# A change to a kernel

A Trainium2 kernel in raw Bass. Each change is traced through the code before it is run; then its result is given, and at the end why.

## The inputs

From the reference program:

~~~python
D_MODEL = 1024
BATCH = 1
SEQ = 256
DEPTH = 2
GRID_W = 64
WIN_H_MAX = 8
WIN_W = 16
COL_BLOCK = 16
COL_SLAB = 32
NA_HEADS = 8
NA_HEAD_DIM = 64
NA_WIDTH = NA_HEADS * NA_HEAD_DIM
GLA_HEADS = 4
GLA_DK = 64
GLA_DV = 128
GLA_QK_WIDTH = GLA_HEADS * GLA_DK
GLA_V_WIDTH = GLA_HEADS * GLA_DV
GLA_GATE_RANK = 16
GLA_TAU = 16.0
GLA_CHUNK = 64
MIX_WIDTH = NA_WIDTH + GLA_V_WIDTH
IN_SPLITS = (NA_WIDTH, NA_WIDTH, NA_WIDTH,
             GLA_QK_WIDTH, GLA_QK_WIDTH,
             GLA_V_WIDTH, GLA_V_WIDTH,
             GLA_GATE_RANK, GLA_GATE_RANK)
IN_WIDTH = sum(IN_SPLITS)
D_FF = 2816
EPS = 1e-6
NEG_INF = -1e30
D_MIX = D_MODEL
HEAD_DIM = 64
FOX_WIDTH = D_MIX // 4
DIL_WIDTH = D_MIX // 4
HGRN_WIDTH = D_MIX // 2
FOX_HEADS = FOX_WIDTH // HEAD_DIM
DIL_HEADS = DIL_WIDTH // HEAD_DIM
HGRN_EXPAND = 128
HGRN_HEADS = HGRN_WIDTH // HGRN_EXPAND
HGRN_VDIM = HGRN_WIDTH // HGRN_HEADS
HGRN_FDIM = HGRN_HEADS * HGRN_EXPAND
HGRN_CHUNK = 64
Q_BLOCK = 128
def setup_inputs(seed=0):
    out = dict(first_inputs(seed))
    for name, value in second_inputs(seed + 1).items():
        if name != "x":
            out[name + "_2"] = value
    return out
def setup_inputs(seed=0):
    import zlib
    import numpy as np
    out = dict(_drawn_inputs(seed))
    spreads = {}
    factors = {'ffn1_norm': 3.252,
     'na_gain': 2.78,
     'b_gate_f': 3.546,
     'b_gate_b': 3.711,
     'gla_gain': 5.325,
     'ffn2_norm': 5.462,
     'ffn1_norm_2': 4.959,
     'mix_norm_2': 3.894,
     'hgrn_lower_bounds_2': 33.114,
     'hgrn_out_norm_2': 27.297,
     'ffn2_norm_2': 5.774,
     'final_norm_2': 8.327}
    for name, (base, spread) in spreads.items():
        noise = np.random.default_rng([zlib.crc32(name.encode()), seed]).standard_normal(out[name].shape)
        drawn = base * np.exp(spread * noise) if base else spread * noise
        out[name] = jnp.asarray(drawn.astype(out[name].dtype))
    for name, factor in factors.items():
        out[name] = (out[name] * factor).astype(out[name].dtype)
    return out
~~~

## The kernel

This version passes the check below. Parts that the changes do not touch are left out, as marked.

~~~python
import numpy as np
import concourse.bass as bass
from concourse import mybir
from contextlib import ExitStack
F32 = mybir.dt.float32
F32R = mybir.dt.float32r
BF16 = mybir.dt.bfloat16
I32 = mybir.dt.int32
U8 = mybir.dt.uint8
ALU = mybir.AluOpType
ACT = mybir.ActivationFunctionType
AX = mybir.AxisListType
P = 128
T = 256
D = 1024
KC = D // P
FF = 2816
GROUPS = FF // 256
LAYERS = 2
UNIT = 2048
SLOTS, RAW = 3, 5
EPS = 1e-6
NEG = -1e30
EXP_LN_SET, SIGMOID_SET = 6, 2
MIX1 = ["gq", "gk", "nq0", "nk0", "nvA", "nvB", "nq1", "nk1", "gvA", "gvB", "gr0", "gr1"]
MIX2 = ["hf0", "hf1", "hq0", "hq1", "fq", "fk", "fvA", "fvB", "dq", "dk", "hgA", "hgB", "hiA", "hiB"]
MIX = [MIX1, MIX2]
# ... lines 28 to 33 stand in the diff
RECURRENCE_AFTER = [10, 13]
UNITS_OUT = 4
LAST_ORDER = (0, 2, 1, 3)
ROWS = [[0, 1, 2, 3], [0, 2, 3, 1]]
ITEMS = [4, 8]
LATE_ITEM = 6
EXP_LATER = [(4, 6, 7, 8), (6,)]
ACT_ITEMS = 6
ALL_GROUPS = [(b, L, j, g) for b in range(2) for L in range(LAYERS) for j in range(2) for g in range(GROUPS)]
EXCHANGED = [at for at in ALL_GROUPS if 0 < at[3] < GROUPS - 1 and at != (0, 0, 0, 1)]
TURNED = [at for at in ALL_GROUPS if at not in EXCHANGED]
FFN_UNITS = 3 * GROUPS
# ... lines 46 to 49 left out
def col_source(b, name):
    if b == 0:
        base = {"nq": 0, "nk": 512, "nv": 1024, "gq": 1536, "gk": 1792, "gv": 2048, "gr": 2560}
    else:
        base = {"fq": 0, "fk": 256, "fv": 512, "dq": 772, "dk": 1028, "dv": 1284,
                "hq": 1540, "hf": 2052, "hi": 2564, "hg": 3076}
    return base[name[:2]] + (256 * int(name[2]) if name[2:] in ("0", "1") else 0)
# ... lines 57 to 59 left out
def build(nc, stream, xt, params, final_gain, code_w, gate_w, forget_w, rpb,
          lower, positions, forget_bias, c_square, c_level, c_col, c_att, c_freq, c_sel, c_reset, spill, out):
    ctx = ExitStack()
    with ctx:
# ... lines 64 to 92 left out
        diag = sb("diag", [P, 64])
# ... lines 94 to 125 left out
        decay_A = part(7168, 2, 4, T)
        pT = part(9216, 2, 512)
        codes, cw = part(9216, T), part(9216 + T, KC, 32)
        qk1, qks1 = part(10240, 2, 2, T), part(11264, 2, 2, T)
        qk2, qks2 = part(10240, 2, 4, T), part(12288, 2, 4, T)
        gw = part(12288, 512)
        sig_tmp = [qk1.rearrange("p a b t -> p (a b) t"), decay_A[:, 0, :, :]]
        na_sq = qks1.rearrange("p a b t -> p (a b) t")
        bias_t, bias_rows = part(12800, 8, 2, P), part(1024, 8, 133)
        slab = [part(at, 512) for at in (12288, 14848, 15360, 4608)]
        att_mask = part(14336, 4 * P)
        tri, dilated = att_mask[:, 0:P], [att_mask[:, P:2 * P], att_mask[:, 2 * P:4 * P]]
        fox_bias = [part(14848, 4, P), h[:, 4:8, :]]
        rotated, rotating = part(3072, 2, 2, T), part(0, 2, 4, T)[:, :, 2:4, :]
        fw = part(9216 + T, KC, 36)
        fc = part(15360, 2, T)[0:36]
        fc_st = act_lo[1][0:36, 0, :]
        nat = part(6144, 2, 512)
        osq, ors = sb("osq", [P, 2, 4]), sb("ors", [P, 2, 4])
        sel, sel_st = sb("sel", [36, 4]), sb("sel_st", [36, 4], F32R)
        near = sb("near", [P, 2, 4, 64])
        banks = ctx.enter_context(nc.psum_tensor("bank", [P, 8, 512], F32))
# ... lines 148 to 153 stand in the diff
        table_loaded, raw_half = sem("table_loaded"), sem("raw_half")
        first_hi, first_lo = sem("first_hi"), sem("first_lo")
        y_ready, y_gained, y_scaled = sem("y_ready"), sem("y_gained"), sem("y_scaled")
        consts_loaded, small_loaded, bias_loaded = sem("consts_loaded"), sem("small_loaded"), sem("bias_loaded")
        mask2_loaded = sem("mask2_loaded")
        raw_ready = [sem(f"raw_ready{s}") for s in range(RAW)]
        hi_done, lo_done, used = sem("hi_done"), sem("lo_done"), sem("used")
        x_in = [sem(f"x_in{i}") for i in range(4)]
        tile_ready, a_ready, at_ready = sem("tile_ready"), sem("a_ready"), sem("at_ready")
        act_out, act_back, act_turned = sem("act_out"), sem("act_back"), sem("act_turned")
        ahi_ready, alo_ready = sem("ahi_ready"), sem("alo_ready")
# ... lines 165 to 171 left out
        d_ready, e_ready, qks_ready, span_ready, span_copied = sem("d_ready"), sem("e_ready"), sem("qks_ready"), sem("span_ready"), sem("span_copied")
# ... lines 173 to 193 left out
        def ffn_use(b, L, j, kind, g):
            if kind == "down":
                off = 3 * g + 4 if g < GROUPS - 1 else FFN_UNITS - 1
            else:
                off = (3 * g - 1 if g else 0) + (kind == "back")
# ... lines 199 to 202 left out
            return 7 * b + 3 * L + j
        def last_row(nn):
            b, L, j = nn // 6, nn // 3 % 2, nn % 3
            return mix_use(b, L, len(MIX[b]) + UNITS_OUT - 1) if j == 1 else ffn_use(b, L, j // 2, "down", GROUPS - 1)
        def plain_no(b, L, i):
            return 8 * LAYERS * b + 8 * L + sum(not is_pair(name) for name in MIX[b][:i + 1])
        def pair_no(b, L, i, t):
            return (4 * L, 4 * LAYERS + 6 * L)[b] + 2 * sum(name[2:] == "B" for name in MIX[b][:i]) + t + 1
        def mix_no(b, L, r):
            return 4 * L + r + 1 if b == 0 else 4 * LAYERS + 2 * L + r
        def ffn_no(b, L, j, g):
# ... lines 214 to 219 stand in the diff
            return 2 * b + L
        def item_no(b, L, i):
            return ITEMS[0] * (LAYERS * b + L * (b == 0)) + ITEMS[1] * L * b + i
        def small_no(b, L):
            return 32 * (L + 1) if b == 0 else 32 * LAYERS + 48 * (L + 1)
        def gain(b, L, col, k):
            at = PCOLS[col][0] + k
            return par_all[:, 2 * b + L, at:at + 1]
        def turn_gain(b, L, j, k):
            if (b, L, j) == (1, 0, 0):
                return entry_gain[:, k:k + 1]
# ... lines 231 to 238 left out
        def turned_head(b, hd):
            return PX[hd][:, T:2 * T] if hd < 2 else PB[b][:, (hd - 2) * T:(hd - 1) * T]
        def turn_bank(b, item):
            return PB[0] if b == 1 and item >= LATE_ITEM else PD[2]
        def head_bank(b, item):
            return PB[1] if b == 1 and item >= LATE_ITEM else PD[3]
        block = ctx.enter_context(nc.Block())
        @block.sync
        def _(sp):
# ... lines 248 to 263 left out
            for dst, src in later:
                sp.dma_start(dst, src).then_inc(table_loaded, 16)
# ... lines 266 to 271 left out
            def shift(L):
                sp.wait_ge(evicted, plain_no(1, L, MIX2.index("dk")))
                for at in (0, 64):
                    for to, start in ((at, at + 8), (at + 8, at)):
                        sp.dma_start(rotated[to:to + 8, :, :, :], rotating[start:start + 8, :, :, :]).then_inc(rot_moved, 16)
# ... lines 277 to 302 left out
        def _(pool):
# ... lines 304 to 307 left out
            def const(dst, src):
                pool.dma_start(dst, src).then_inc(consts_loaded, 16)
# ... lines 310 to 319 left out
            for L in range(LAYERS):
# ... lines 321 to 326 left out
                for b2 in range(2):
                    for row in range(4):
                        src = bass.AP(tensor=rpb.tensor, offset=rpb.offset + L * 8 * 465 + (4 + row) * 31 - 8 * (b2 + 1),
                                      ap=[[1, 16], [465, 8], [1, 133]])
                        pool.dma_start(bias_rows[64 * b2 + row:64 * b2 + 64:4, :, :], src).then_inc(bias_loaded, 16)
                pool.wait_ge(bias_loaded, 128 * (L + 1))
                for hd in range(8):
                    for J in range(2):
                        base = bias_rows[:, hd, 8 * (1 - J):]
                        windows = bass.AP(tensor=base.tensor, offset=base.offset, ap=[base.ap[0], [31, 4], [1, 32]])
                        pool.tensor_tensor(bias_t[:, hd, J, :].rearrange("p (r c) -> p r c", r=4), windows,
# ... lines 338 to 349 left out
        def _(pe):
# ... lines 351 to 358 left out
            def column_unit(dst, u, between=None):
                hi, lo = ready(u)
                for c in range(2):
                    for k in range(KC):
                        w = slice(k * 256 + c * P, k * 256 + (c + 1) * P)
# ... lines 364 to 371 left out
            def gate_up(banks, u, t, kk, k):
                tok = slice(t * P, (t + 1) * P)
                return wide(banks[t][:, :], h_hi[:, k, tok], h_lo[:, k, tok], slice(kk * 512, kk * 512 + 512), u, k == 0, k == KC - 1)
            def row(u, i, kk, a_hi, a_lo, start, stop):
                t, half = i % 2, i // 2
                tok = slice(t * P, (t + 1) * P)
                return wide(PD[i][:, :], a_hi[:, kk, tok], a_lo[:, kk, tok], slice(kk * D + half * 512, kk * D + half * 512 + 512), u, start, stop)
# ... lines 379 to 408 left out
            def spin(source, n):
                for _ in range(n):
                    mm(PD[3][:, 0:P], source, source, start=True, stop=True)
# ... lines 412 to 420 left out
            def first_terms(banks, u, term, kk, k):
                for t in range(2):
                    tok = slice(t * P, (t + 1) * P)
                    a, w = ((h_hi, w_hi), (h_lo, w_hi), (h_hi, w_lo))[term]
                    last = mm(banks[t][:, :], a[:, k, tok], w[u][:, kk * 512:kk * 512 + 512], start=(k == 0 and term == 0), stop=(k == KC - 1 and term == 2))
# ... lines 426 to 428 left out
            def first_front(banks, nn, v):
                for half in range(2):
                    two = (2 * half, 2 * half + 1)
                    pe.wait_ge(hhi_ready, 4 * nn + half + 1)
                    for kk in two:
                        pe.wait_ge((first_hi, half_hi, hi_done, hi_done)[kk], 1)
                        first_terms(banks, 0, 0, kk, kk)
# ... lines 436 to 440 left out
                    for kk in two:
                        first_terms(banks, 0, 1, kk, kk)
                    for kk in two:
                        pe.wait_ge((first_lo, half_lo, lo_done, lo_done)[kk], 1)
                        last = first_terms(banks, 0, 2, kk, kk)
                return last
            def first_back(banks, nn):
                for half in range(2):
# ... lines 449 to 451 left out
                    for kk in two:
                        first_terms(banks, 1, 0, kk, kk + 4)
                    pe.wait_ge(hlo_ready, 4 * nn + half + 3)
                    for kk in two:
                        first_terms(banks, 1, 1, kk, kk + 4)
                    pe.wait_ge((half_lo, lo_done)[half], 2)
                    for kk in two:
                        last = first_terms(banks, 1, 2, kk, kk + 4)
                return last
            def ffn(b, L, j):
                nn = norm_no(b, L, 2 * j)
                v = x_no(b, L, 2 * j)
                def front(banks, g):
# ... lines 465 to 469 left out
                    if u == 0:
                        first_front(banks, nn, v).then_inc(used, 1)
                        return
                    for kk in range(4):
                        if g == 0 and kk % 2 == 0:
                            pe.wait_ge(hlo_ready, 4 * nn + kk // 2 + 1)
                        for t in range(2):
                            last = gate_up(banks, u, t, kk, kk)
# ... lines 478 to 481 left out
                def back(banks, g):
                    u = ffn_use(b, L, j, "back", g)
                    if u == 1:
                        first_back(banks, nn).then_inc(used, 1)
                        return
                    ready(u)
                    for t in range(2):
                        for kk in range(4):
                            if g == 0 and t == 0 and kk % 2 == 0:
                                pe.wait_ge(hlo_ready, 4 * nn + 2 + kk // 2 + 1)
                            last = gate_up(banks, u, t, kk, kk + 4)
# ... lines 493 to 502 left out
                        pe.wait_ge(a_ready, 2 * ffn_no(b, L, j, 0) + 2)
                    row_unit(ffn_use(b, L, j, "down", g), act_hi[g % 2], act_lo[g % 2], g == 0, between)
                front(PD, 0)
                back(PD, 0)
                for g in range(1, GROUPS):
                    front(PB, g)
                    if (b, L, j, g - 1) in TURNED:
                        turn_act(g - 1)
                    back(PB, g)
                    down(g - 1, {(0, 3): lambda: turn_act(GROUPS - 1)} if g == GROUPS - 1 else {})
                pe.wait_ge(alo_ready, ffn_no(b, L, j, GROUPS - 1) + 1)
                following = x_no(b, L, 1) if j == 0 else x_no(b, L, 3) if (b, L) != (1, LAYERS - 1) else None
# ... lines 515 to 522 stand in the diff
                return ap.rearrange("p (n two m) -> p n two m", two=2, m=m)[:, :, 1, :]
            def quarters(b, kind):
                halves = (0,) if b == 1 and kind == 32 else (0, 1)
                if b == 0:
                    return [(2 * pair + e, 2 * n2 + n, q) for pair in range(2) for n2 in range(2) for n in range(2) for q in halves for e in range(2)]
                return [(hd, 2 * n2 + n, q) for hd in range(4) for n2 in range(2) for n in range(2) for q in halves]
            def span_step(b, L, t):
# ... lines 530 to 538 stand in the diff
                            rows, ch = head_rows(b, hd)
                            o, at = far_place(b, j, hd)
                            last = mm(PD[o][:, at:at + P], src[rows, 1, ch, j * P:(j + 1) * P], src[rows, 0, ch, (1 - j) * P:(2 - j) * P],
                                      start=True, stop=True)
# ... lines 543 to 549 stand in the diff
                        if b == 1 and kind < 32:
                            to, queries = upper(to, kind), upper(queries, kind)
                        last = mm(to, keys_of, queries, start=True, stop=True)
                else:
                    for pair in range(2):
                        for n2 in range(2):
# ... lines 556 to 562 stand in the diff
                last.then_inc(span_ready, 1)
            def recurrence_out(b, L):
                pe.wait_ge(span_copied, len(STEPS) * (layer_no(b, L) + 1))
                pe.wait_ge(near_copied, layer_no(b, L) + 1)
                if b == 0:
                    pe.wait_ge(far_copied, L + 1)
                pe.wait_ge(pair_evicted, pair_no(b, L, (9, 13)[b], 1))
                for t in range(2):
                    tok = slice(t * P, (t + 1) * P)
                    for hd in range(4):
                        cols = slice(hd * P, (hd + 1) * P)
                        tiles = range(1 if b == 1 and t == 0 else 2)
                        for s in tiles:
                            last = mm((PD, PB)[b][t][:, cols], decay_A[:, s, hd, tok], rv[:, s, cols], start=(s == 0), stop=(s == tiles[-1]))
                    last.then_inc(o_ready, 1)
            def recurrence_turns(b, L):
# ... lines 579 to 583 left out
                if b == 0:
                    pe.wait_ge(evicted, plain_no(b, L, RECURRENCE_AFTER[b]))
                for hd in range(4):
                    for t in range(2):
                        last = nc.tensor.transpose(turned_head(b, hd)[:, t * P:(t + 1) * P], nat[:, t, hd * P:(hd + 1) * P], ident)
                    if hd % 2:
                        last.then_inc(o_turned, 1)
            def slab_scores(L, i):
# ... lines 592 to 596 left out
                for j in range(4):
                    for e in range(2):
                        rows = slice(64 * e, 64 * e + 64)
                        slab_keys = ak[rows, i, :].rearrange("p (r c) -> p r c", c=64)[:, :, SLAB_COLUMN[j]:SLAB_COLUMN[j] + 32]
                        last = mm(PX[e][64 * (j % 2):64 * (j % 2) + 64, (j // 2) * P:(j // 2 + 1) * P], aq[rows, i, 64 * (3 - j):64 * (4 - j)],
                                  slab_keys, start=True, stop=True)
                last.then_inc(score_ready, 1)
            def slab_heads(L, i):
# ... lines 605 to 611 left out
                for j in range(4):
                    for e in range(2):
                        at = (2 * e + j // 2) * P + 64 * (j % 2)
                        last = mm(PD[3][64 * e:64 * e + 64, 64 * (3 - j):64 * (4 - j)], slab[j][:, i * P + 64 * e:i * P + 64 * e + 64],
                                  pT[:, i % 2, at:at + 64], start=True, stop=True)
                last.then_inc(head_ready, 1)
            def scores(b, L, i):
# ... lines 619 to 632 left out
                q = slice(tile * P, (tile + 1) * P)
                for e in range(2):
                    rows = slice(64 * e, 64 * e + 64)
                    n = keys(b, tile)
                    last = mm(PX[e][:, 0:n], aq[rows, hp, q], ak[rows, hp, 0:n], start=True, stop=True)
                last.then_inc(score_ready, 1)
            def forget_rows(L):
                pe.wait_ge(forget_ready, L + 1)
                for hd in range(4):
                    last = mm(PX[hd // 2][:, (hd % 2) * T:(hd % 2 + 1) * T], sel_st[:, hd:hd + 1].to_broadcast((36, P)), fc_st,
# ... lines 643 to 673 left out
            def entry_unit(b, L):
                nn, v, u = norm_no(b, L, 1), x_no(b, L, 1), mix_use(b, L, 0)
                rows, width = ((64, 64), (100, CODES_ST))[b]
                hi, lo = ready(u)
                pe.wait_ge(code_split, 2 * (layer_no(b, L) + 1))
                for k in range(KC):
                    if k % 2 == 0:
                        pe.wait_ge(hlo_ready, 4 * nn + k // 2 + 1)
                        for kk in (k, k + 1):
                            w = slice(kk * width, kk * width + rows)
                            code = products(PD[0][0:rows, 0:T], [(code_st[:, w], h_hi[:, kk, :]), (code_st[:, w], h_lo[:, kk, :])], kk == 0, kk == KC - 1)
                        if k == KC - 2:
                            code.then_inc(code_ready, 1)
                    for c in range(2):
                        w = slice(k * 256 + c * P, k * 256 + (c + 1) * P)
                        last = products(PD[1 + c][:, 0:T], [(hi[:, w], h_hi[:, k, :]), (hi[:, w], h_lo[:, k, :]), (lo[:, w], h_hi[:, k, :])],
# ... lines 690 to 693 left out
                    if k == 5:
                        pe.wait_ge(rms_ready, v + 1)
                        for t in range(2):
                            made = mm(PD[3][:, t * P:(t + 1) * P], rms[:, t:t + 1].to_broadcast((P, P)), ident, start=True, stop=True)
# ... lines 698 to 708 left out
            def pair_unit(b, L, i):
# ... lines 710 to 712 left out
                for t in range(2):
                    if not back:
                        wait_bank(b, L, i, t)
                    tok = slice(t * P, (t + 1) * P)
                    for kk in range(4):
                        k = kk + 4 * back
                        last = wide(PB[t][:, :], h_hi[:, k, tok], h_lo[:, k, tok], slice(kk * 512, kk * 512 + 512), u, k == 0, k == KC - 1)
# ... lines 720 to 722 left out
            def code_gates(L):
                pe.wait_ge(code_copied, L + 1)
                pe.wait_ge(small_loaded, small_no(0, L))
                for c in (0, 2, 1, 3):
                    rows = slice(32 * (c // 2), 32 * (c // 2) + 32)
                    last = mm(PD[3 * (c // 2)][:, (c % 2) * T:(c % 2 + 1) * T], gw[rows, c * P:(c + 1) * P], codes[rows, :],
                              start=True, stop=True)
                last.then_inc(z_ready, 1)
            def norm_sums(L):
                pe.wait_ge(nsum, L + 1)
                mm(PX[0][:, 0:T], ones, na_sq[:, 0, :], start=True, stop=True).then_inc(nms, 1)
            def slot(b, L, i):
                item, turned = ITEM_AFTER[b].get(i), TURN_AFTER[b].get(i)
                far = b == 0 and SPAN_AFTER[b].get(i) == 8
                if far:
# ... lines 738 to 745 stand in the diff
                    heads(b, L, turned)
                if i == RECURRENCE_AFTER[b]:
                    recurrence_out(b, L)
                    if b == 0:
                        norm_sums(L)
            def mixing(b, L):
                nunits = len(MIX[b])
                pe.wait_ge(level_ready, 1)
                entry_unit(b, L)
                if b == 0:
                    code_gates(L)
                for i in range(1, nunits):
                    if is_pair(MIX[b][i]):
                        pair_unit(b, L, i)
                    else:
                        wait_bank(b, L, i, i % 2)
                        column_unit(PB[i % 2], mix_use(b, L, i), (lambda: recurrence_turns(b, L)) if b == 1 and i == RECURRENCE_AFTER[b] + 1 else None)
# ... lines 763 to 765 left out
                for r in range(UNITS_OUT):
# ... lines 767 to 770 left out
                    if r < UNITS_OUT - 1:
# ... lines 772 to 775 left out
                        if TURN_AFTER[b].get(nunits + r) == 7:
# ... lines 777 to 789 left out
        def _(act):
# ... lines 791 to 798 left out
            def half_high(u, half):
                act.wait_ge(raw_ready[u], 16)
                cols = slice(half * UNIT // 2, (half + 1) * UNIT // 2)
# ... lines 802 to 828 left out
            def rsqrt(dst, src, scale):
                fn(dst, src, ACT.Ln, bias=eps[:, :], scale=scale)
                act.drain()
                return fn(dst, dst, ACT.Exp, scale=-0.5)
            def ffn(b, L, j):
                v = x_no(b, L, 2 * j)
                def use_of(kind, g):
                    return ffn_use(b, L, j, kind, g)
                def gates(g):
                    if g >= 1:
                        act.wait_ge(alo_ready, ffn_no(b, L, j, g))
                    for t in range(2):
# ... lines 841 to 844 left out
                        src = (PD if g == 0 else PB)[t][:, 0:256]
                        fn(gate_s[:, t, :], src, ACT.Sigmoid, scale=rms[:, t:t + 1]).then_inc(sig_done, 1)
                def act_high(g):
                    if (b, L, j, g) in TURNED:
                        act.wait_ge(at_ready, TURNED.index((b, L, j, g)) + 1)
                        src = PT[:, :]
                    else:
                        act.wait_ge(act_turned, spill_no(b, L, j, g) + 1)
                        src = act_t
                    fn(act_hi[g % 2][:, :, :].rearrange("p a b -> p (a b)"), src, ACT.Copy).then_inc(ahi_ready, 1)
# ... lines 855 to 860 left out
                else:
                    turned_hi(b, L, 2 * j, [0])
                    act.wait_ge(raw_half, 16)
                    for q in range(2):
                        cols = slice(q * UNIT // 4, (q + 1) * UNIT // 4)
# ... lines 866 to 909 left out
            def evict_pair(b, L, i, t):
                kind = MIX[b][i][:2]
                dst = {"gv": rv, "hi": rv, "nv": av, "fv": av, "hg": rg_tok}[kind]
# ... lines 913 to 916 left out
                if kind == "hg":
# ... lines 918 to 925 left out
            def gate_half(L, half):
                two = slice(2 * half, 2 * half + 2)
                act.wait_ge(z_ready, L + 1)
                for c in (2 * half, 2 * half + 1):
                    fn(dec[:, c, :], PD[3 * half][:, (c % 2) * T:(c % 2 + 1) * T], ACT.Identity, bias=gain(0, L, "bias", c))
                act.drain()
                softplus(qks1.rearrange("p a b t -> p (a b) t")[:, two, :], dec[:, two, :])
# ... lines 933 to 940 left out
            def span_exp(b, L, t):
                act.wait_ge(d_ready, (len(STEPS) - 1) * layer_no(b, L) + t)
                fn(dec[:, :, :], dec[:, :, :], ACT.Exp, scale=(1 / 16, 1.0)[b]).then_inc(e_ready, 1)
            def span_copy(b, L, t):
                assert STEPS[t] == 64
                act.wait_ge(span_ready, len(STEPS) * layer_no(b, L) + t + 1)
                for n in range(2 - b):
                    rows = slice(64 * n, 64 * n + 64)
                    for o in range(2):
                        base = decay_A[rows, 0, o, 64 - 64 * n:T]
                        dst = bass.AP(tensor=base.tensor, offset=base.offset, ap=[base.ap[0], [4 * T + P, 2], [2 * T, 2], [1, 64]])
                        ins = fn(dst, PD[o][rows, 0:T].rearrange("p (j h t) -> p j h t", j=2, h=2), ACT.Copy)
                ins.then_inc(span_copied, 1)
            def far_place(o):
                base = decay_A[:, 0, o, P:T]
                return bass.AP(tensor=base.tensor, offset=base.offset, ap=[base.ap[0], [4 * T - P, 2], [2 * T, 2], [1, P]])
            def far_copy(L):
                act.wait_ge(span_ready, len(STEPS) * layer_no(0, L) + 9)
                fn(far_place(1), PD[1][:, :].rearrange("p (j h t) -> p j h t", j=2, h=2), ACT.Copy).then_inc(far_copied, 1)
            def recurrence_rs(b, L):
                lno = layer_no(b, L)
                for t in range(2):
                    act.wait_ge(o_ready, 2 * lno + t + 1)
                    for hd in range(4):
                        fn(cum[:, hd, t * P:(t + 1) * P], (PD, PB)[b][t][:, hd * P:(hd + 1) * P], ACT.Square, accum_out=osq[:, t, hd:hd + 1])
# ... lines 966 to 970 left out
            def mixing(b, L):
# ... lines 972 to 984 left out
                fn(rs[:, :], PD[3][:, 0:T], ACT.Copy).then_inc(rs_ready, 1)
# ... lines 986 to 988 left out
                def softmax(i):
# ... lines 990 to 993 left out
                    for e in range(groups):
                        if b == 0:
                            act.wait_ge(part_masked, 4 * no + e + 1)
                        at = slice(e * 512 // groups, e * 512 // groups + n)
# ... lines 998 to 1006 left out
                def copy_pt(i):
# ... lines 1008 to 1011 left out
                    dst, src = (a.rearrange("p (e k) -> p e k", e=2)[:, :, 0:keys(b, i % 2)] for a in (pT[:, i % 2, :], turn_bank(b, i)[:, :]))
                    fn(dst, src, ACT.Copy).then_inc(pt_copied, 1)
# ... lines 1014 to 1032 left out
                def half_sigmoid(i):
                    half = i - (nunits - 2)
                    pair = slice(2 * half, 2 * half + 2)
# ... lines 1036 to 1039 left out
                for i in range(nunits + UNITS_OUT - 1):
                    r = i - nunits
                    name = MIX[b][i] if i < nunits else ""
                    item, turned, t = ITEM_AFTER[b].get(i), TURN_AFTER[b].get(i), SPAN_AFTER[b].get(i, 99)
                    late = i > RECURRENCE_AFTER[b]
# ... lines 1045 to 1058 left out
                    if i - 1 in EXP_LATER[b]:
                        span_exp(b, L, SPAN_AFTER[b][i - 1] + 2)
                    if b == 1 and r == 0:
                        split_mixed(2)
                    if t == 7:
                        span_copy(b, L, t)
                    if b == 1 and i == 1:
                        softplus(dec[:, :, :], qk2[:, 1, :, :], 2 * L + 1)
                    if b == 0 and i == RECURRENCE_AFTER[b]:
# ... lines 1068 to 1075 left out
                    if b == 1 and i == 1:
                        act.wait_ge(z_less, L + 1)
                        for c in range(4):
                            fn(qks2[:, 0, c, :], dec[:, c, :], ACT.Abs, bias=lb_all[:, L, 3, c:c + 1])
                        act.drain()
                        fn(qks2[:, 0, :, :], qks2[:, 0, :, :], ACT.Exp, scale=-1.0)
                        act.drain()
                        fn(qks2[:, 0, :, :], qks2[:, 0, :, :], ACT.Ln, bias=1.0).then_inc(rg_done, 1)
                        for c in range(4):
                            ins = fn(qk2[:, 1, c, :], qk2[:, 1, c, :], ACT.Exp, bias=lb_all[:, L, 1, c:c + 1])
                        ins.then_inc(z_exp, 1)
                    if b == 1 and i in (1, 2):
                        pair = slice(2 * (i - 1), 2 * i)
                        act.wait_ge(evicted, plain_no(b, L, i + 1))
                        fn(sig_tmp[1][:, pair, :], qk2[:, 0, pair, :], ACT.Exp, scale=-1.0)
# ... lines 1091 to 1094 left out
                    if turned is not None and not (b == 0 and i == RECURRENCE_AFTER[b]):
# ... lines 1096 to 1102 left out
                    if b == 0 and i == RECURRENCE_AFTER[b]:
                        act.wait_ge(nms, L + 1)
                        rsqrt(na_sq[:, 1, :], PX[0][:, 0:T], 1.0 / 512).then_inc(nrs, 1)
                    if i == RECURRENCE_AFTER[b]:
                        recurrence_rs(b, L)
                    if b == 0 and i == RECURRENCE_AFTER[b]:
# ... lines 1109 to 1115 left out
                    if i + 1 in SPAN_AFTER[b] and SPAN_AFTER[b][i + 1] == 0:
                        span_exp(b, L, 1)
                    if t + 2 < len(STEPS) and i not in EXP_LATER[b]:
# ... lines 1119 to 1167 left out
        def _(dve):
# ... lines 1169 to 1177 left out
            def half_low(u, half):
                cols = slice(half * UNIT // 2, (half + 1) * UNIT // 2)
# ... lines 1180 to 1184 left out
            def update(nn, scale, pieces):
                for i in pieces:
# ... lines 1187 to 1190 left out
                    stt(piece(x, i), PD[i][:, :], scale, piece(x, i), ALU.mult, ALU.add).then_inc(x_ready, 1)
# ... lines 1192 to 1203 left out
            def ffn(b, L, j):
                nn = norm_no(b, L, 2 * j)
                at = x_no(b, L, 2 * j)
                def use_of(kind, g):
                    return ffn_use(b, L, j, kind, g)
                def gated(g):
                    no = ffn_no(b, L, j, g)
                    banks = PD if g == 0 else PB
                    for t in range(2):
                        dve.wait_ge(sig_done, 2 * no + t + 1)
                        stt(gate_s[:, t, :], banks[t][:, 0:256], rms[:, t:t + 1], gate_s[:, t, :], ALU.mult, ALU.mult)
# ... lines 1215 to 1217 left out
                        stt(act[:, t, :], banks[t][:, 256:512], rms[:, t:t + 1], gate_s[:, t, :], ALU.mult, ALU.mult).then_inc(a_ready, 1)
# ... lines 1219 to 1245 left out
                else:
                    turned_lo(b, L, 2 * j, [0])
                    for q in range(2):
                        cols = slice(q * UNIT // 4, (q + 1) * UNIT // 4)
# ... lines 1250 to 1301 left out
            def span_decay(b, L, t):
                m = STEPS[t]
# ... lines 1304 to 1327 left out
                    add(chunk(fq, 3), chunk(fx, 3), ft[:, :, 2:3])
                    less(chunk(fk, 1), ft[:, :, 1:2], chunk(fx, 1))
                    ins = less(chunk(fk, 0), ft[:, :, 4:5], chunk(fx, 0))
                    if b == 0:
                        less(chunk(fq, 1), bt[:, :, 1:2], chunk(bx, 1))
                        less(chunk(fq, 0), bt[:, :, 4:5], chunk(bx, 0))
                        v.tensor_copy(chunk(fk, 2), chunk(bx, 2))
                        ins = add(chunk(fk, 3), chunk(bx, 3), bt[:, :, 2:3])
                ins.then_inc(d_ready, 1)
            def span_scale(b, L, t):
                if t == 0:
                    dve.drain().then_inc(qks_ready, 1)
# ... lines 1340 to 1346 stand in the diff
                    tt(halves(qks2[:, 0, :, :], m)[1], halves(qk2[:, 0, :, :], m)[1], halves(dec[:, :, :], m)[1], ALU.mult)
                    tt(halves(qks2[:, 1, :, :], m)[0], halves(qk2[:, 1, :, :], m)[0], halves(dec[:, :, :], m)[0], ALU.mult)\
                        .then_inc(qks_ready, 1)
            def span_copy(b, L, t):
                kind = STEPS[t]
                dve.wait_ge(span_ready, len(STEPS) * layer_no(b, L) + t + 1)
                if kind == 64:
                    return
                if kind == 128:
                    if b == 0:
                        base = decay_A[:, 0, 0, P:T]
                        dst = bass.AP(tensor=base.tensor, offset=base.offset, ap=[base.ap[0], [4 * T - P, 2], [2 * T, 2], [1, P]])
                        ins = v.tensor_copy(dst, PD[0][:, :].rearrange("p (j h t) -> p j h t", j=2, h=2))
                    else:
                        ins = v.tensor_copy(decay_A[:, 0, :, P:T], PD[0][:, :].rearrange("p (h t) -> p h t", h=4))
# ... lines 1362 to 1368 stand in the diff
                    mask = level[:, 1, MASKED.index(kind), None, :].to_broadcast((P, 4, 64))
                    for o in range(2):
                        to, mk, fr = (a.rearrange("p k (n two m) -> p k n two m", two=2, m=kind)[:, :, :, 1, :] for a in (dst[:, o], mask, src[:, o]))
                        ins = v.copy_predicated(to, mk, fr)
                else:
                    ins = v.copy_predicated(dst, wide(level[:, b, MASKED.index(kind), None, None, :], P, 2, 4, 64), src)
                ins.then_inc(span_copied, 1)
                dve.drain()
            def near_copy(b, L):
                for n in range(2):
                    rows = slice(64 * n, 64 * n + 64)
                    base = decay_A[rows, 0, 0, 64 * n:T]
                    dst = bass.AP(tensor=base.tensor, offset=base.offset, ap=[base.ap[0], [4 * T + P, 2], [T, 4], [1, 64]])
                    ins = v.tensor_copy(dst, near[rows, :, :, :])
                ins.then_inc(near_copied, 1)
            def scans(src, dst, next_use=None):
                for c in range(4):
                    if c == 2 and next_use is not None:
                        split(next_use)
                    v.tensor_tensor_scan(dst[:, c, :], reset[:, :], src[:, c, :], 0.0, ALU.mult, ALU.add)
# ... lines 1389 to 1394 left out
            def gate_sums(L):
                tmp = qks1.rearrange("p a b t -> p (a b) t")
                for half in range(2):
                    two = slice(2 * half, 2 * half + 2)
# ... lines 1399 to 1406 left out
            def forget_sums(L):
# ... lines 1408 to 1411 left out
                v.tensor_copy(z, PD[0][0:36, 0:T])
                dve.drain()
                tt(z, z, PD[0][64:100, 0:T], ALU.add)
# ... lines 1415 to 1428 left out
            def fox_tables(L):
                dve.wait_ge(rows_ready, L + 1)
                for i in range(2):
                    two = slice(2 * i, 2 * i + 2)
                    rows = PX[i][:, :].rearrange("p (h k) -> p h k", h=2)
                    v.tensor_copy(fox_bias[1][:, two, 0:P], rows[:, :, 0:P])
                    tt(fox_bias[0][:, two, :], rows[:, :, 0:P], wide(tri[:, None, :], P, 2, P), ALU.add)
                    tt(fox_bias[1][:, two, P:T], rows[:, :, P:T], wide(tri[:, None, :], P, 2, P), ALU.add)
                dve.drain().then_inc(fox_ready, 1)
            def evict(b, L, i):
                name = MIX[b][i]
                kind, half = name[:2], int(name[2]) if len(name) > 2 else 0
                dve.wait_ge(used, mix_use(b, L, i) + 1)
                src = banks[:, 3:5, 0:T] if i == 0 else PB[i % 2][:, :].rearrange("p (c t) -> p c t", c=2)
                pair = slice(2 * half, 2 * half + 2)
                if kind == "nq":
                    for c in range(2):
                        dst = aq[:, 2 * half + c, :]
                        rev = bass.AP(tensor=dst.tensor, offset=dst.offset + T - 1, ap=[dst.ap[0], [-1, 4], [-4, 64]])
                        ins = stt(rev, src[:, c, :].rearrange("p (r c) -> p r c", c=64), 0.125, rs[:, :].rearrange("p (r c) -> p r c", c=64),
# ... lines 1449 to 1451 left out
                dst = {"nk": ak[:, pair, :], "gr": rg[:, pair, :],
                       "fq": aq[:, 0:2, :], "fk": ak[:, 0:2, :], "dq": aq[:, 2:4, :], "dk": ak[:, 2:4, :],
                       "gq": qk1[:, 0, :, :], "gk": qk1[:, 1, :, :],
                       "hq": qk2[:, 0, pair, :], "hf": qk2[:, 1, pair, :]}[kind]
                if kind in ("gq", "fq", "dq"):
                    stt(dst, src, 0.125, wide(rs[:, None, :], P, 2, T), ALU.mult, ALU.mult).then_inc(evicted, 1)
                else:
                    tt(dst, src, wide(rs[:, None, :], P, 2, T), ALU.mult).then_inc(evicted, 1)
            def hgrn_front(L):
                z, mx, mn = qk2[:, 1, :, :], qks2[:, 1, :, :], qks2[:, 0, :, :]
# ... lines 1462 to 1481 left out
                tt(qk2[:, 0, :, :], qk2[:, 0, :, :], sig_tmp[1], ALU.mult)
# ... lines 1483 to 1488 left out
            def scaled(b, L):
                lno = layer_no(b, L)
                for t in range(2):
                    to = nat[:, t, :].rearrange("p (h c) -> p h c", h=4)
# ... lines 1493 to 1497 left out
                    tt(to, to if b else PD[t][:, :].rearrange("p (h c) -> p h c", h=4), wide(ors[:, t, :, None], P, 4, P), ALU.mult).then_inc(o_read, 1)
            def gated_out(b, L, k):
                dve.wait_ge(o_turned, 2 * layer_no(b, L) + k + 1)
                for hd in (2 * k, 2 * k + 1):
                    if b == 0:
                        ins = stt(h[:, 4 + hd, :], turned_head(b, hd), gain(b, L, "rgain", hd), rg[:, hd, :], ALU.mult, ALU.mult)
                    else:
                        ins = ts(h[:, 4 + hd, :], turned_head(b, hd), gain(b, L, "rgain", hd), None, ALU.mult)
                ins.then_inc(mix_ready, 1)
            def silu_half(L, k):
                two = slice(2 * k, 2 * k + 2)
                dve.wait_ge(gate_ready, 2 * L + k + 1)
                tt(rg[:, two, :], rg[:, two, :], sig_tmp[0][:, two, :], ALU.mult)
            def mixed_lo(b, L, r):
                dve.wait_ge(mixhi_ready, 4 * layer_no(b, L) + r + 1)
                two = slice(2 * ROWS[b][r], 2 * ROWS[b][r] + 2)
                tt(act_lo[r % 2][:, :, :], h[:, two, :], act_hi[r % 2][:, :, :].bitcast(F32), ALU.subtract).then_inc(mixlo_ready, 1)
            def mixing(b, L):
# ... lines 1516 to 1527 left out
                if b == 0:
                    dve.wait_ge(code_ready, lno + 1)
                    tt(codes[0:64, :], PD[0][0:64, 0:T], rs[0:64, :], ALU.mult).then_inc(code_copied, 1)
# ... lines 1531 to 1591 left out
                for i in range((0, 5)[b], nunits + UNITS_OUT - 2):
                    r = i - nunits
                    name = MIX[b][i] if i < nunits else ""
                    item, t = ITEM_AFTER[b].get(i), SPAN_AFTER[b].get(i, 99)
                    opens = b == 0 and i + 1 in SPAN_AFTER[0] and SPAN_AFTER[0][i + 1] == 0
                    late = i in SPAN_AFTER[b] or item is not None or r >= 0 or opens
# ... lines 1598 to 1601 left out
                    if b == 0 and i == RECURRENCE_AFTER[b]:
                        span_copy(b, L, t)
                    if name and not is_pair(name):
                        evict(b, L, i)
                    if b == 0 and i == nunits - 1:
                        mixed_lo(b, L, 1)
                        for k in range(2):
                            silu_half(L, k)
                        dve.drain()
                    if not late:
                        split(mix_use(b, L, i + 3))
                    if b == 0 and i == 0:
                        gate_sums(L)
# ... lines 1615 to 1622 stand in the diff
                            split(mix_use(b, L, 8))
                    elif b == 1 and i == ROTATE_AFTER:
                        rotate(L)
                    if b == 0 and i == RECURRENCE_AFTER[b]:
                        norm_squares(L)
                    if i == RECURRENCE_AFTER[b]:
                        split(mix_use(b, L, i + 3))
                    if b == 0 and i == RECURRENCE_AFTER[b]:
                        norm_gain(L)
                        scaled(b, L)
                        mixed_lo(b, L, 0)
                    if t + 1 < len(STEPS):
# ... lines 1635 to 1645 left out
                    if b == 1 and i == RECURRENCE_AFTER[b]:
                        dve.wait_ge(gate_ready, 2 * lno + 2)
                        scaled(b, L)
                    if b == 1 and i == 8:
                        base = decay_A[64:P, 0, 0, 0:64]
                        v.memset(bass.AP(tensor=base.tensor, offset=base.offset, ap=[base.ap[0], [4 * T + P, 2], [T, 4], [1, 64]]), 0.0)
# ... lines 1652 to 1655 left out
                    if t + 2 < len(STEPS):
# ... lines 1657 to 1661 left out
                    if late and i != RECURRENCE_AFTER[b] and (b, i) != (1, 5):
# ... lines 1663 to 1719 left out
            tt(diag[:, :], ident[:, 0:64], ident[:, 64:P], ALU.add)
# ... lines 1721 to 1728 left out
            def last_update(at):
# ... lines 1730 to 1734 left out
                stt(piece(x, i), PD[i][:, :], 0.5, piece(x, i), ALU.mult, ALU.add).then_inc(x_ready, 1)
# ... lines 1736 to 1759 left out
CODES_ST = 100
# ... lines 1761 to 1790 left out
    for at, tile, n in ((P, 0, P), (2 * P, 1, T)):
# ... lines 1792 to 1804 left out
def weight_stream(i):
# ... lines 1806 to 1809 left out
    for b in range(2):
        g1, u1, d1, w_in, w_out, g2, u2, d2 = (i[k] for k in names[b])
        for L in range(LAYERS):
            def ffn(j, g, u, d):
# ... lines 1814 to 1817 left out
                def down(n):
                    rows = d[L][256 * n:256 * n + 256]
                    if (b, L, j, n) in TURNED:
                        out.append(rows.reshape(2, P, D).transpose(1, 0, 2).reshape(P, UNIT))
                    else:
                        out.append(rows.reshape(4, 2, 32, D).transpose(0, 2, 1, 3).reshape(P, UNIT))
# ... lines 1824 to 1841 left out
def kernel(**inputs):
# ... lines 1843 to 1852 left out
        for L in range(LAYERS):
# ... lines 1854 to 1864 left out
    for L in range(LAYERS):
# ... lines 1866 to 1879 left out
    args = [nc.dram_tensor(n, a.shape, mybir.dt.from_np(a.dtype), kind="ExternalInput").ap() for n, a in arrays.items()]
    out = nc.dram_tensor("out", (P, 2, D), F32, kind="ExternalOutput").ap()
    spill = nc.dram_tensor("spill", (2, 4, P, 64), F32, kind="Internal").ap()
# ... lines 1883 to 1885 left out
~~~

## The check

Each version is built for the chip and then run in the instruction-level simulator with its race detector on. The run must end, and the outputs must be finite and agree with the reference within bounds. A version can fail by a data race, a semaphore race, a deadlock, NaN or inf, wrong values, a read of memory that it has not written, or a refusal by the build. The simulator fills memory that was never written with NaN and refuses most reads of bytes that still belong to an earlier tile.

## Change 1, to the kernel above

~~~diff
--- before.py
+++ after.py
@@ -28,6 +28,8 @@
 STEPS = ["diag", 32, 16, 8, 4, 2, 1, 64, 128]
 MASKED = [32, 16, 8, 4, 2, 1]
 SPAN_AFTER = [{i + 2: i for i in range(9)}, {i + 5: i for i in range(9)}]
+SPANS_AT = [{3: (0, 1), 5: (2, 3), **{t + 2: (t,) for t in range(4, 9)}}, {6: (0, 1), **{t + 5: (t,) for t in range(2, 9)}}]
+SECOND = [(1, 3), (1,)]
 ITEM_AFTER = [{6: 0, 7: 1, 8: 2, 9: 3}, {6: 0, 7: 1, 8: 2, 9: 3, 11: 4, 12: 5, 13: 6, 14: 7}]
 TURN_AFTER = [{i + 1: n for i, n in items.items()} for items in ITEM_AFTER]
 ROTATE_AFTER = 10
@@ -148,6 +150,7 @@
         bank = [banks[:, i, :] for i in range(8)]
         PB, PD, PX = bank[0:2], bank[2:6], bank[6:8]
         PS = banks[:, 2:4, :]
+        qks_second = decay_A[:, 0, :, :].rearrange("p (a b) t -> p a b t", a=2)
         XB, PT = bank[0:2] + bank[6:8], bank[6]
         square_loaded, params_loaded, level_ready = sem("square_loaded"), sem("params_loaded"), sem("level_ready")
         half_hi, half_lo = sem("half_hi"), sem("half_lo")
@@ -214,6 +217,10 @@
             return (4 * b + 2 * L + j) * GROUPS + g
         def spill_no(b, L, j, g):
             return EXCHANGED.index((b, L, j, g))
+        def scaled_tile(b, t):
+            return qks2 if b == 1 else qks_second if t == 3 else qks1
+        def span_columns(b, t):
+            return T if t in SECOND[b] else 0
         def keys(b, tile):
             return P if b == 1 and tile == 0 else T
         def layer_no(b, L):
@@ -515,8 +522,8 @@
                 last_row_unit(ffn_use(b, L, j, "down", GROUPS - 1), act_hi[(GROUPS - 1) % 2], act_lo[(GROUPS - 1) % 2], nn, following)
             def head_rows(b, hd):
                 return (slice(64 * (hd % 2), 64 * (hd % 2) + 64), hd // 2) if b == 0 else (slice(0, P), hd)
-            def near_place(hd, n):
-                return slice(64 * (n % 2), 64 * (n % 2) + 64), hd % 2, 64 * (2 * (n // 2) + hd // 2)
+            def near_place(b, t, hd, n):
+                return slice(64 * (n % 2), 64 * (n % 2) + 64), hd % 2, span_columns(b, t) + 64 * (2 * (n // 2) + hd // 2)
             def far_place(b, j, hd):
                 return (hd % 2, P * (2 * j + hd // 2)) if b == 0 else (0, P * hd)
             def upper(ap, m):
@@ -530,9 +537,9 @@
                 kind = STEPS[t]
                 base = len(STEPS) * layer_no(b, L) + t
                 pe.wait_ge(qks_ready, base + 1)
-                if t >= 1:
-                    pe.wait_ge(span_copied, base)
-                src = (qk1, qk2)[b] if kind == "diag" else (qks1, qks2)[b]
+                if t >= 2:
+                    pe.wait_ge(span_copied, base - (t in SECOND[b]))
+                src = (qk1, qk2)[b] if kind == "diag" else scaled_tile(b, t)
                 if kind == 128:
                     for j in range(2 - b):
                         for hd in range(4):
@@ -543,7 +550,7 @@
                 elif kind in MASKED:
                     for hd, n, q in quarters(b, kind):
                         rows, ch = head_rows(b, hd)
-                        half, o, at = near_place(hd, n)
+                        half, o, at = near_place(b, t, hd, n)
                         at_keys, at_queries = 32 * q, 32 * (1 - q if kind == 32 else q)
                         to = PD[o][half.start + at_keys:half.start + at_keys + 32, at + at_queries:at + at_queries + 32]
                         keys_of, queries = (src[rows, which, ch, 64 * n + first:64 * n + first + 32] for which, first in ((1, at_keys), (0, at_queries)))
@@ -556,7 +563,7 @@
                             for n in ((2 * n2, 2 * n2 + 1) if b == 0 or kind != 64 else (2 * n2,)):
                                 for hd in (2 * pair, 2 * pair + 1):
                                     rows, ch = head_rows(b, hd)
-                                    half, o, at = near_place(hd, n)
+                                    half, o, at = near_place(b, t, hd, n)
                                     m = n ^ 1 if kind == 64 else n
                                     to, queries = PD[o][half, at:at + 64], src[rows, 0, ch, 64 * m:64 * m + 64]
                                     last = mm(to, src[rows, 1, ch, 64 * n:64 * n + 64], queries, start=True, stop=True)
@@ -738,8 +745,8 @@
                     span_step(b, L, 8)
                 if turned is not None and turned < 7:
                     transposes(b, L, turned)
-                if i in SPAN_AFTER[b] and not far:
-                    span_step(b, L, SPAN_AFTER[b][i])
+                for t in SPANS_AT[b].get(i, ()) if not far else ():
+                    span_step(b, L, t)
                 if item is not None:
                     scores(b, L, item)
                 if turned is not None:
@@ -1340,7 +1347,7 @@
                     return
                 dve.wait_ge(e_ready, (len(STEPS) - 1) * layer_no(b, L) + t)
                 if b == 0:
-                    tt(qks1.rearrange("p a b t -> p (a b t)"), qk1.rearrange("p a b t -> p (a b t)"),
+                    tt(scaled_tile(0, t).rearrange("p a b t -> p (a b t)"), qk1.rearrange("p a b t -> p (a b t)"),
                        dec[:, :, :].rearrange("p a t -> p (a t)"), ALU.mult).then_inc(qks_ready, 1)
                 else:
                     m = STEPS[t]
@@ -1362,7 +1369,8 @@
                     ins.then_inc(span_copied, 1)
                     return
                 dst = near.rearrange("p j (h o) t -> p o (j h) t", o=2)
-                src = PS[:, :, 0:T].rearrange("p o (n t) -> p o n t", t=64)
+                at = span_columns(b, t)
+                src = PS[:, :, at:at + T].rearrange("p o (n t) -> p o n t", t=64)
                 if kind == "diag":
                     ins = tt(dst, src, wide(diag[:, None, None, :], P, 2, 4, 64), ALU.mult)
                 elif b == 1:
@@ -1615,8 +1623,9 @@
                     if opens:
                         span_scale(b, L, 0)
                         span_decay(b, L, 1)
-                    if t < len(STEPS) and not (b == 0 and i == RECURRENCE_AFTER[b]):
-                        span_copy(b, L, t)
+                    if not (b == 0 and i == RECURRENCE_AFTER[b]):
+                        for done in SPANS_AT[b].get(i, ()):
+                            span_copy(b, L, done)
                     if item is not None:
                         masked(item)
                         if b == 1 and item == 0:
~~~

### Trace

1. Hunks in order.
- Hunk 1 adds `SPANS_AT` and `SECOND`. Block 0 runs steps (0,1) at slot 3, (2,3) at slot 5, and 4..8 at slots 6..10. Block 1 runs (0,1) at slot 6 and 2..8 at slots 7..13.
- Hunk 2 adds `qks_second`, a view of `decay_A[:, 0]`.
- Hunk 3 adds `scaled_tile` and `span_columns` (column offset 256 for the second step of a pair).
- Hunk 4 makes `near_place` use that offset in PD[0] and PD[1].
- Hunk 5 changes the `span_copied` wait in `span_step` and the source tile.
- Hunks 6 and 7 pass `b, t` to `near_place`.
- Hunk 8 makes the PE slot loop over `SPANS_AT`.
- Hunk 9 makes `span_scale` write `scaled_tile(0, t)`.
- Hunk 10 makes `span_copy` read `PS` at the offset.
- Hunk 11 makes the DVE loop copy by `SPANS_AT`.

2. Shapes of the new view. `decay_A = part(7168, 2, 4, T)`, so `decay_A[:, 0, :, :]` is [128, 4, 256], and `(a b) t -> a b t` with a=2 gives [128, 2, 2, 256], the shape of `qks1`. The flattened `"p a b t -> p (a b t)"` has 1024 elements on each side of the multiply. It is SBUF, a legal VectorE output and a legal matmul operand. The bank has 512 fp32, and 256 + 64*3 + 64 = 512, so the second half fits. `PS = banks[:, 2:4, :]` is PD[0] and PD[1], matching `PD[o]`. These operands are sound.

3. Does `qks_second` damage decay data in block 0? It is written when DVE scales step 3. With `SPAN_AFTER[0]` = {2:0, 3:1, 4:2, ...}, the `if t + 1 < len(STEPS)` branch runs at slot 4 with t=2; its body is left out, but the scale of t+1 belongs there. PE reads the tile at slot 5. The first printed decay writers are the step-7 copies on ACT behind `act.wait_ge(span_ready, ... + t + 1)`, that is, after eight steps of the layer. `near_copy`, the 64 copies and the 128 copies cover all four block kinds later, so the scratch values do not survive.

4. Can `qks1` be overwritten too early in block 0? Scale 1 comes at slot 2, where copy 0 no longer stands in front of it. Step 0 reads `qk1` (`kind == "diag"`), so nothing is lost. Scale 2 comes at slot 3, after copies 0 and 1, and copy 1 waits `span_ready` >= 2, so PE has finished reading step 1's tile. Scale 3 at slot 4 writes the other tile. Scale 4 at slot 5 follows copies 2 and 3, with `span_ready` >= 4. In block 1, scale 1 at slot 5 writes `qks2` while step 0 reads `qk2`; scale 2 at slot 6 follows copy 1. The tile reuse holds.

5. Counts for deadlock, layer 0 of block 0. Steps 0 and 1 need `qks_ready` 1 and 2, which DVE issues at slots 1 and 2. `span_copied` reaches 2 at slot 3. Step 2 waits for 2 (base 2, not in `SECOND`). Step 3 waits `base - 1` = 2. Step 4 waits for 4, reached by DVE at slot 5 before PE needs it at slot 6. Step 7 waits for 7, step 8 for 8, the latter from ACT. Block 1: step 1 has no copy wait and step 2 waits base+0 = 2 relative. PE never waits for a copy that needs a later PE step. The printed waits make no cycle, and each is a monotone >= wait.

6. Does copy 1 read unwritten PSUM? Kind 32 writes only off-diagonal quarters, and `copy_predicated` takes a whole source, now at columns 256..511. PD banks were filled over all 512 columns by `wide(banks[t][:, :], ...)` and `row`. The mask drops the stale values. This closes on the earlier FFN writes.

7. What orders PE's second step against DVE's copy of the first? The old line was `if t >= 1: pe.wait_ge(span_copied, base)`: step t started only after copy t-1. Now step 1 has no `span_copied` wait, and step 3 waits for only 2. Run slot 3: PE finishes step 0, `last.then_inc(span_ready, 1)` gives 1, and step 1 needs `qks_ready` 2. DVE's scale 1 (issued at slot 2, before its slot-3 copies) supplies that without waiting for copy 0. DVE at slot 3 passes `dve.wait_ge(span_ready, 1)` and runs `ins = tt(dst, src, wide(diag...))`, reading `PS[:, :, 0:256]`, which is banks 2 and 3, all 128 partitions. Meanwhile PE runs step 1, 32 matmuls in block 0 (2 pairs × 2 × 2 × 2 × 2), into `PD[o][..., 256 + ...]`: the same banks 2 and 3, with key rows in all four quadrants.

8. Are disjoint columns enough? The byte ranges do not meet: 0..255 against 256..511. The Trainium skill's PSUM page says a bank is the unit: a TensorE write and a VectorE read on one bank × 32-partition quadrant collide even at disjoint columns, raising `PSUM_COLLISION` and mostly returning wrong data to the reader. The column split therefore does not order or separate them. The question stays open only if some other wait covers the pair.

9. Candidates for such a wait. Between the two calls PE executes only `pe.wait_ge(qks_ready, base + 1)`. For step 1 that value exists before copy 0 begins. For step 3, scale 3 was issued at slot 4, before copy 2 at slot 5, and `span_copied` 2 was reached at slot 3. Neither holds PE back. DVE's copy 0 waits for `span_ready` 1, not 2, so it does not wait for step 1 to finish either. The same pairing recurs at block 0 slot 5 and block 1 slot 6, in each layer.

10. The surrounding printed code keeps engines on separate banks when PE runs on: `recurrence_out` increments `o_ready` per t with PD[t] (PB[t] in block 1) distinct, the `code_ready` release frees PD[0] while PE goes on in PD[1], PD[2] and PD[3], and in block 0 the 128 step is evicted from PD[0] by DVE and PD[1] by ACT. The paired spans have no such separation.

11. Weighing. Tile reuse, shapes, counts and final decay contents all close. The one open fault is the unordered TensorE write against the VectorE read in banks 2 and 3. It appears first at block 0, layer 0, slot 3, when copy 0 meets step 1, and no printed wait covers it. The forecast is a PSUM bank conflict. The remaining doubt is whether the detector judges by bank or by bytes; by bytes alone this version would go through.

Verdict before the run: it fails with a data race (chance of passing: 30 in 100).

### Result

The version failed with a data race.

~~~text
PsumBankConflict: PSUM bank conflict (core 0): DVE READ(bank) and the earlier PE WRITE(bank) both use PSUM bank 2, partitions 0-31, and nothing orders them: the earlier instruction is PE instruction #1102 and engine DVE is only synchronized with PE instructions through #1085.
Prior Instruction I-2341 :  PE Matmult out=[dt.float32@bank_set+1376:[[4096, 32], [1, 32]]] in=[dt.float32@arena_set+11552:[[15872, 64], [1, 32]], dt.float32@arena_set+12032:[[15872, 64], [1, 32]]] start_tensor_calc=True stop_tensor_calc=True tile_size=(64, 32) tile_position=(0, 0) 
Current Instruction I-15470 : DVE TensorTensor wait:S[span_ready]>=1 out=[dt.float32@near_set:[[512, 128], [64, 2], [128, 4], [1, 64]]] in=[dt.float32@bank_set+1024:[[4096, 128], [512, 2], [1, 256]], dt.float32@diag_set:[[64, 128], [0, 2], [0, 4], [1, 64]]] op=AluOpType.mult  update:S[span_copied]++1
~~~

## Trying a fix

Step 7 found it: PE #1102 writes bank 2 from +1376, column 352 (256 + 64 + 32), while copy 0, starting at +1024, waits only `span_ready` >= 1, covering #1085. A pair's first copy must wait for its second step; `span_copy` serves all pairs.

~~~diff
--- before.py
+++ after.py
@@ -1357,5 +1357,5 @@
             def span_copy(b, L, t):
                 kind = STEPS[t]
-                dve.wait_ge(span_ready, len(STEPS) * layer_no(b, L) + t + 1)
+                dve.wait_ge(span_ready, len(STEPS) * layer_no(b, L) + t + 1 + (t + 1 in SECOND[b]))
                 if kind == 64:
                     return
~~~

Copies 0 and 2 in block 0, and copy 0 in block 1, now follow both matmul steps. The next pair still waits for both copies. The longer wait should not deadlock: the second step's scale is issued one slot earlier, and PE needs no copy between the two steps. The main doubt is a left-out use of `decay_A` or another hazard hidden by the first stop. Chance of passing: 82 in 100.

The patched version passed the check.

The run confirms the longer wait and the count: no deadlock, and no hidden fault showed; it was not run on a chip. The patch cures the fault and keeps the paired slots, giving up the overlap of a pair's first copy with its second step. "must wait for its second step" is too strong: placing that step in other free banks, through `near_place` and `span_copy`, could also do. The forecast's "issued one slot earlier" rests on a left-out branch body.

## Why change 1 failed

The deciding rule is on the Trainium skill's PSUM page: two engines may not touch one bank × quadrant at the same time, even in disjoint columns. Before the change, `if t >= 1: pe.wait_ge(span_copied, base)` kept each step of a layer after the first behind the previous copy.

A chip would be harmed whenever the write and the read meet in one bank × quadrant: the skill page gives `PSUM_COLLISION` and mostly wrong data to the reader (not run).

The trace in hindsight. Steps 7 to 9 decided it. The `span_copied` counts of step 5 (2, 2, 4, 7, 8) hold, and the longer wait of the patched version does not disturb them.

One detail of step 10 is false: the printed write to PD[3] stands under `if k == 5`, before `code_ready` is raised at `k == KC - 2`, so after that release the printed code of `entry_unit` shows PE going on in PD[1] and PD[2] only. The step's conclusion does not rest on it.

Two more details are too wide. Step 6's whole source is true of block 0 only; in block 1 `copy_predicated` takes the `[:, :, :, 1, :]` halves. Step 9's "only" is true of step 1; step 3 also executes the `span_copied` wait, which step 9 goes on to count. Neither changes the outcome.

The slots that steps 3, 4, 5, 7 and 9 give to the scales of span steps 1 to 4 rest on a branch, `if t + 1 < len(STEPS)`, whose body is left out. The failing run settles step 11's doubt: the detector judges by bank and partitions, not by bytes. The slot-5 and block 1 pairs likely had the same fault, but the message does not name them; the patched line covers them too.

To carry over. When a change drops a wait between two engines' accesses to PSUM and separates them by columns instead, check that the two land in different banks or quadrants, or that another wait still orders them; disjoint columns of one bank × quadrant do not suffice.
